# A change to a kernel

A Trainium2 kernel in Tile. Each change is traced through the code before it is run; then its result is given, and at the end why.

## The inputs

From the reference program:

~~~python
D_MODEL = 1024
BATCH = 1
SEQ = 512
DEPTH = 2
GRID_W = 64
CTX_LEN = 256
RMS_EPS = 1e-6
N_MOD = 6
RWKV_HEADS = 8
RWKV_HEAD_DIM = 64
RWKV_DIM = RWKV_HEADS * RWKV_HEAD_DIM
RWKV_DECAY_LORA = 64
RWKV_ICLR_LORA = 64
RWKV_GATE_LORA = 160
RWKV_LNX_EPS = 64e-5
GDN_HEADS = 4
GDN_HEAD_DIM = 128
GDN_DIM = GDN_HEADS * GDN_HEAD_DIM
GDN_CONV_W = 5
GDN_CHUNK = 64
ATTN_Q_HEADS = 8
ATTN_KV_HEADS = 2
ATTN_GROUP = ATTN_Q_HEADS // ATTN_KV_HEADS
ATTN_HEAD_DIM = 64
ATTN_Q_DIM = ATTN_Q_HEADS * ATTN_HEAD_DIM
ATTN_KV_DIM = ATTN_KV_HEADS * ATTN_HEAD_DIM
ATTN_BLOCK = 128
ROPE_THETA = 10000.0
N_BRANCH = 3
FFN_HIDDEN = -(-8 * D_MODEL // (3 * 256)) * 256
IN_SIZES = (3 * RWKV_DIM, 3 * GDN_DIM, GDN_DIM, ATTN_Q_DIM, 2 * ATTN_KV_DIM)
IN_DIM = 3 * RWKV_DIM + 4 * GDN_DIM + ATTN_Q_DIM + 2 * ATTN_KV_DIM
IN_SPLIT_POINTS = (3 * RWKV_DIM, 3 * RWKV_DIM + 3 * GDN_DIM, 3 * RWKV_DIM + 4 * GDN_DIM, 3 * RWKV_DIM + 4 * GDN_DIM + ATTN_Q_DIM)
~~~

The reference program's inputs, by name, type and shape:

~~~text
x: float32 [1, 512, 1024]
c: float32 [1, 1024]
ctx: float32 [1, 256, 1024]
c_ctx: float32 [1024]
ada_w: float32 [2, 1024, 6144]
ada_b: float32 [2, 6144]
norm1: float32 [2, 1024]
norm2: float32 [2, 1024]
w_in: float32 [2, 1024, 4352]
rwkv_mu_x: float32 [2, 3, 1024]
rwkv_mu_rkv: float32 [2, 3, 512]
rwkv_w0: float32 [2, 2, 512]
rwkv_w1: float32 [2, 2, 1024, 64]
rwkv_w2: float32 [2, 2, 64, 512]
rwkv_a0: float32 [2, 2, 512]
rwkv_a1: float32 [2, 2, 1024, 64]
rwkv_a2: float32 [2, 2, 64, 512]
rwkv_g1: float32 [2, 1024, 160]
rwkv_g2: float32 [2, 160, 512]
rwkv_k_k: float32 [2, 512]
rwkv_k_a: float32 [2, 512]
rwkv_r_k: float32 [2, 8, 64]
rwkv_lnx_w: float32 [2, 512]
rwkv_lnx_b: float32 [2, 512]
gdn_conv: float32 [2, 1536, 5]
gdn_w_alpha: float32 [2, 2, 1024, 4]
gdn_dt_bias: float32 [2, 2, 4]
gdn_A_log: float32 [2, 2, 4]
gdn_w_beta: float32 [2, 2, 1024, 4]
gdn_norm: float32 [2, 128]
attn_q_norm: float32 [2, 64]
attn_k_norm: float32 [2, 64]
w_up_a: float32 [2, 512, 1024]
w_up_b: float32 [2, 512, 1024]
w_up_c: float32 [2, 512, 1024]
w_gate: float32 [2, 1024, 3072]
b_gate: float32 [2, 3072]
w_out: float32 [2, 1024, 1024]
ffn_w1: float32 [2, 1024, 2816]
ffn_w3: float32 [2, 1024, 2816]
ffn_w2: float32 [2, 2816, 1024]
final_norm: float32 [1024]
~~~

## The kernel

This version passes the check below. Parts that the changes do not touch are left out, as marked.

~~~python
import math
import numpy as np
import concourse.bass as bass
import concourse.tile as tile
from concourse import mybir
F32 = mybir.dt.float32
F32R = mybir.dt.float32r
AF = mybir.ActivationFunctionType
ALU = mybir.AluOpType
AX = mybir.AxisListType
D = 1024
KT = 8
DEPTH = 2
TC, TL = 256, 512
# ... lines 15 to 24 left out
PV = {}
# ... lines 26 to 49 left out
NCO = _c
# ... lines 51 to 53 left out
def constants():
# ... lines 55 to 79 left out
    row, col = tt // GRID_W, tt % GRID_W
# ... lines 81 to 96 left out
    cb = np.zeros((128, 5))
# ... lines 98 to 104 left out
def tiles_of(w):
    L, K, M = w.shape
    return w.reshape(L, K // 128, 128, M // 128, 128).transpose(0, 3, 2, 1, 4)
def layout(i):
# ... lines 109 to 117 left out
    for nm, key in (("win", "w_in"), ("wg", "w_gate"), ("wa", "w_up_a"), ("wb", "w_up_b"), ("wc", "w_up_c"),
                    ("wo", "w_out"), ("f1", "ffn_w1"), ("f3", "ffn_w3"), ("f2", "ffn_w2")):
# ... lines 120 to 142 left out
    for nm in ("k_k", "k_a", "r_k", "lnx_w", "lnx_b"):
# ... lines 144 to 151 left out
    for nm in ("dt_bias", "A_log"):
        b, _ = PV[nm]
# ... lines 154 to 159 left out
class Prog:
# ... lines 161 to 167 left out
    def pv(self, name, i=0):
        o, _ = PV[name]
        return self.P[:, o + i:o + i + 1]
    def co(self, name, lo=0, hi=None):
        o, w = CO[name]
        return self.C[:, o + lo:o + (w if hi is None else hi)]
# ... lines 174 to 180 left out
    def load_w(self, src, kt=KT):
# ... lines 182 to 184 left out
    def mm3(self, ps, wh, wl, xh, xl, first=True, last=True):
        nc = self.nc
        nc.tensor.matmul(ps, wh, xh, start=first, stop=False)
        nc.tensor.matmul(ps, wh, xl, start=False, stop=False)
        nc.tensor.matmul(ps, wl, xh, start=False, stop=last)
    def psd(self, seg):
        n = TL if seg == "L" else TC
        return self.pp.tile([128, n], F32, name="d" + seg, tag="d" + seg, bufs=2 if seg == "L" else 1)
# ... lines 193 to 200 left out
    def build(self):
        nc, tc, A = self.nc, self.tc, self.A
        pool = lambda name, bufs=1, **k: tc.tile_pool(name=name, bufs=bufs, **k)
        with pool("cst") as cst, pool("wp", 2) as wp, pool("pp", 2, space=bass.MemoryType.PSUM) as pp, \
                pool("dr", space=bass.MemoryType.DRAM) as dr, pool("hp") as hp, pool("sb", 2) as sb:
            self.cst, self.wp, self.pp, self.dr, self.hp, self.sb = cst, wp, pp, dr, hp, sb
            C = cst.tile([128, NCO], F32, name="C")
# ... lines 208 to 237 left out
    def ada(self, l, n, pool, tag, bufs=2):
        nc, A = self.nc, self.A
        ps = self.pp.tile([128, 512], F32, name="adaps", tag=tag, bufs=2)
# ... lines 241 to 249 left out
        nc.scalar.copy(sb, ps)
        mp = self.pp.tile([128, 4, 2], F32, name="adamp", tag=tag, bufs=2)
        for m in range(4):
            nc.tensor.matmul(mp[:, m, :], sb[:, 128 * m:128 * m + 128], self.co("sel2"), start=True, stop=True)
        ob, _ = PV["ada_b"]
        b = self.Ps[l][:, ob + 4 * n:ob + 4 * n + 4].unsqueeze(2).to_broadcast([128, 4, 2])
        nc.vector.tensor_tensor(self.MODs[l][:, 4 * n:4 * n + 4, :], mp, b, ALU.add)
    def scale_vec(self, l, name, which, normname):
        nc = self.nc
        g = self.cst.tile([128, 8, 2], F32, name=f"{name}{l}")
        o, _ = PV[normname]
        nb = self.Ps[l][:, o:o + 8].unsqueeze(2).to_broadcast([128, 8, 2])
        nc.vector.scalar_tensor_tensor(g, self.MODs[l][:, 8 * which:8 * which + 8, :], 1.0, nb, ALU.add, ALU.mult)
        return g
    def rstd_from(self, dst, ps, scale, eps, post=None):
        nc = self.nc
        nc.scalar.activation(dst, ps, AF.Ln, bias=eps, scale=scale)
        nc.scalar.activation(dst, dst, AF.Exp, scale=-0.5, bias=post if post is not None else 0.0)
    def norm(self, x, n, gain, shift, hi, lo, pool, col):
        nc = self.nc
        seg = "L" if n == TL else "C"
        ps = self.psd(seg)
        for k in range(KT):
            sq = pool.tile([128, n], F32, name="sq", tag="nt" + seg)
            nc.scalar.activation(sq, x(k), AF.Square)
            nc.tensor.matmul(ps, self.co("ones"), sq, start=(k == 0), stop=(k == KT - 1))
        rs = pool.tile([128, n], F32, name="rs", tag="nr" + seg, bufs=1)
        self.rstd_from(rs, ps, 1.0 / D, self.co("cb", 0, 1))
        for k in range(KT):
            t = pool.tile([128, n], F32, name="nt", tag="nt" + seg)
            nc.vector.tensor_tensor(t, x(k), rs, ALU.mult)
            nc.vector.tensor_scalar(t, t, gain[:, k, col:col + 1], shift[:, k, col:col + 1], ALU.mult, ALU.add)
            nc.scalar.copy(hi[:, k, :], t)
            nc.gpsimd.tensor_tensor(lo[:, k, :], t, hi[:, k, :].bitcast(F32), ALU.subtract)
    def htiles(self, what):
        return {s: (self.hp.tile([128, KT, n], F32R, name=what + "h", tag="hh" + s),
                    self.hp.tile([128, KT, n], F32R, name=what + "l", tag="hl" + s)) for s, n in (("L", TL), ("C", TC))}
    def norm1(self, l, x, pool):
        G1 = self.scale_vec(l, "G1", 1, "norm1")
        self.h = self.htiles("h")
        for s, n, col in (("C", TC, 1), ("L", TL, 0)):
            xt = x[s]
            self.norm(lambda k: xt[:, k, :], n, G1, self.MODs[l][:, 0:8, :], self.h[s][0], self.h[s][1], pool, col)
    def layer(self):
        nc, tc, l = self.nc, self.tc, self.l
        self.segs = ["L"] if self.last else ["L", "C"]
        self.S12 = ["C", "L"]
        self.yd = {b: self.dr.tile([128, 4, T], F32, name=f"y{b}{l}") for b in "abc"}
        self.gd = self.dr.tile([128, 4, T], F32, name=f"g{l}")
        self.zd = self.dr.tile([128, 4, T], F32, name=f"z{l}")
        self.td = self.dr.tile([128, 24, T], F32, name=f"t{l}")
        self.hbg = self.sb.tile([128, 24], F32, name="hb", tag="hb")
        o, _ = PV["b_gate"]
# ... lines 303 to 307 left out
        with pool("sx") as self.sx:
            with pool("sl") as self.sc:
                self.lora_g()
                self.gdn_scalars()
            with pool("sa") as self.sc:
                self.attention()
            if self.stop("attn"):
                return
# ... lines 316 to 321 stand in the diff
                    u()
                for p in range(2):
                    self.units = (g_tiles(1) if p == 0 else []) + z_tiles(p)
                    if p == 1:
                        self.units += gates[:6]
                        del gates[:6]
                    self.g_begin(p)
                    n = -(-len(self.units) // 6)
                    for grp in (("C", 0), ("L", 0), ("L", 1)):
# ... lines 331 to 337 left out
        with pool("sr") as self.sc:
            self.R = {j: {} for j in range(4)}
# ... lines 340 to 343 left out
            for j in range(4):
# ... lines 345 to 350 left out
                for grp in (("C", 0), ("L", 0), ("L", 1)):
# ... lines 352 to 359 left out
    def zt(self, nm, n=TL):
        return self.sb.tile([128, TL], F32, name=nm, tag="z", bufs=4)[:, :n]
    def page(self, seg, name, tag="p", bufs=1):
        n = TL if seg == "L" else TC
        return self.sc.tile([128, n], F32, name=name, tag=tag + seg, bufs=bufs)
# ... lines 365 to 370 left out
    def gate(self, m):
# ... lines 372 to 374 left out
        for s in self.segs:
            n = TL if s == "L" else TC
            t = self.zt("tg", n)
            nc.scalar.activation(t, pg[s], AF.Tanh, bias=self.hbg[:, m:m + 1], scale=0.5)
            t0 = TC if s == "L" else 0
            nc.sync.dma_start(self.td[:, m, t0:t0 + n], t)
    def shifted(self, ps, n, width, scale, rows=128, prow=0):
# ... lines 382 to 385 left out
        nc.scalar.activation(up[:rows, width:width + n], ps[prow:prow + rows], AF.Copy, scale=scale)
        return up
    def lora(self, c0, w, mi):
        nc, sc = self.nc, self.sc
        mo, _ = PV["mu_x"]
        wt = self.wp.tile([128, 8, 128], F32, name="l1w", tag="wst")
        nc.sync.dma_start(wt[:, :, 0:w], self.A["l1"][self.l][:, :, c0:c0 + w])
        wm = self.wp.tile([128, 8, 128], F32, name="l1m", tag="wst")
        nw = 128 if w == 128 else 32
        mub = self.P[:, mo + 8 * mi:mo + 8 * mi + 8].unsqueeze(2).to_broadcast([128, 8, nw])
        if w == 128:
            nc.vector.tensor_tensor(wm, wt, mub, ALU.mult)
            nc.vector.tensor_tensor(wt, wt, wm, ALU.subtract)
            return wt, wm
        nc.vector.tensor_tensor(wm[:, :, 32:64], wt[:, :, 0:32], mub, ALU.mult)
        nc.vector.tensor_tensor(wm[:, :, 0:32], wt[:, :, 0:32], wm[:, :, 32:64], ALU.subtract)
        nc.vector.tensor_copy(wm[:, :, 64:128], wt[:, :, 32:96])
        return wm
    def mixed(self, s, psq, up, rows=128):
# ... lines 405 to 408 left out
        return z
    def lora_dense(self, wq, wm, segs):
        wh, wl = self.split(wm[:])
        ps = self.dense(wh, wl, self.h, segs)
        up = {s: self.shifted(ps[s], TL if s == "L" else TC, 1, 0.5) for s in segs}
        wh, wl = self.split(wq[:])
# ... lines 415 to 421 stand in the diff
        for s in self.S12:
            n = TL if s == "L" else TC
            self.gdn_rows(s, n, ps[s])
            if s not in self.segs:
                continue
            z = self.mixed(s, ps, self.shifted(ps[s], n, 1, 0.5, 32, 32), 32)
            nc.scalar.activation(z[0:32], z[0:32], AF.Tanh, scale=0.5)
            nc.vector.tensor_scalar(z[0:32], z[0:32], 0.5, 0.5, ALU.mult, ALU.add)
            g = sc.tile([128, n], F32R, name="ghx" + s, bufs=1)
            nc.scalar.copy(g[0:32], z[0:32])
            nc.vector.tensor_tensor(g[32:64], z[0:32], g[0:32].bitcast(F32), ALU.subtract)
            nc.scalar.copy(g[64:96], z[0:32])
            gh["x", s] = g
        wq, wm = self.lora(256, 128, 2)
        psq, up = self.lora_dense(wq, wm, self.segs)
        for s in self.segs:
            n = TL if s == "L" else TC
            z = self.mixed(s, psq, up[s])
            nc.scalar.activation(z, z, AF.Tanh, scale=0.5)
# ... lines 441 to 443 left out
            nc.scalar.copy(g, z)
            nc.gpsimd.tensor_tensor(gl, z, g[:].bitcast(F32), ALU.subtract)
            gh["g", s] = (g, gl)
        for j in range(4):
            g2 = self.g2_weights(j)
            for s in self.segs:
                n = TL if s == "L" else TC
                ps = self.psd(s)
                self.mm3(ps, g2[0], g2[1], *gh["g", s], True, False)
                nc.tensor.matmul(ps, g2[2], gh["x", s][0:96], start=False, stop=True)
                z = self.zt("gj", n)
                nc.scalar.copy(z, ps)
                t0 = TC if s == "L" else 0
                nc.sync.dma_start(self.gd[:, j, t0:t0 + n], z)
    def lora_wa(self):
        nc, l, sc = self.nc, self.l, self.sc
        self.hid = {}
        for i, what in enumerate("wa"):
# ... lines 462 to 474 left out
        o, _ = PV["w0"]
        nc.vector.tensor_scalar(self.hb2, self.P[:, o:o + 16], 0.5, None, ALU.mult)
    def r_tile(self, j, ti):
        nc, A, l = self.nc, self.A, self.l
        mo, _ = PV["mu_rkv"]
        nm = "rkv"[ti]
        segs = self.segs if nm == "r" else self.S12
        wh, wl = self.load_w(A["win"][l, 4 * ti + j])
        ps = self.dense(wh, wl, self.h, segs)
# ... lines 484 to 487 left out
        for s in segs:
# ... lines 489 to 492 left out
            t = self.page(s, nm, bufs=7)
# ... lines 494 to 509 left out
    def r_begin(self, j):
        nc, A, l, sc, R = self.nc, self.A, self.l, self.sc, self.R[j]
# ... lines 512 to 514 left out
        self.S = sc.tile([128, 2, 64], F32, name="S", tag="S", bufs=3)
# ... lines 516 to 522 left out
    def inverse(self, MT):
        nc, sc, pp = self.nc, self.sc, self.pp
# ... lines 525 to 531 left out
        L, X = i1("Lm", 272), i1("X", 272)
# ... lines 533 to 554 left out
        for o in range(2):
            W = sc.tile([128, 16, 2, 16], F32, name="W", tag="i2", bufs=6)
            src = sq(X).rearrange("p i j -> p j i") if o == 0 else sq(X)
# ... lines 558 to 576 left out
        TT = sc.tile([128, 8, 64], F32, name="TT", tag="TT", bufs=2)
        nc.vector.tensor_tensor(TT, mm(Y2, XB2), XB2, ALU.add)
        return TT
    def r_group(self, j, seg, g):
        nc, l, sc, pp = self.nc, self.l, self.sc, self.pp
        outs = seg in self.segs
        final = seg == "L" and g == 1
        base = (lambda d: 0) if seg == "C" else (lambda d: 256 * (g if d == 0 else 1 - g))
        K = {nm: self.R[j].get((nm, seg)) for nm in ("r", "k", "v", "kk", "o", "ks")}
        rows = lambda h: slice(64 * h, 64 * h + 64)
# ... lines 587 to 589 left out
        e2 = lambda nm: sc.tile([128, 2, 256], F32, name=nm, tag="e2", bufs=4)
        cs, aa = e2("cs"), e2("aa")
        for d in range(2):
            ps = pp.tile([128, 2, 256], F32, name="lps", tag="sp", bufs=2)
            for i, nm in enumerate("wa"):
                hid = self.hid[nm, seg][rows(d), base(d):base(d) + 256]
                nc.tensor.matmul(ps[:, i, :], self.wa2[rows(d), i, :], hid, start=True, stop=True)
            for i, dst in enumerate((cs, aa)):
                src = ps[:, i, :] if d == 0 else ps[:, i, ::-1]
                nc.scalar.activation(dst[:, d, :], src, AF.Tanh, bias=self.hb2[:, 8 * i + 4 * d + j:8 * i + 4 * d + j + 1], scale=0.5)
# ... lines 600 to 604 left out
        c4 = lambda ap: ap.rearrange("p (c t) -> p c t", t=64)
        nc.scalar.activation(EC[:, :, :, 1:65], cs[:].rearrange("p d (c t) -> p d c t", t=64), AF.Exp, scale=-KAPPA)
        EL = sc.tile([128, 2, 4], F32, name="EL", tag="EL", bufs=2)
        nc.gpsimd.tensor_copy(EL, EC[:, :, :, 64])
        Ei = e2("Ei")
        nc.scalar.activation(Ei, cs, AF.Exp, scale=KAPPA)
        kd = e2("kd")
        nc.vector.tensor_scalar(kd, aa, self.ka2[:, 0:1], self.ka2[:, 1:2], ALU.mult, ALU.add)
        AR = sc.tile([128, 2, 4, 2, 64], F32, name="AR", tag="AR", bufs=2)
        BK = sc.tile([128, 2, 9, 64], F32, name="BK", tag="BK", bufs=1)
        for d in range(2):
            nc.vector.tensor_tensor(kd[:, d, :], kd[:, d, :], sl(K["k"], d), ALU.mult)
            nc.vector.scalar_tensor_tensor(aa[:, d, :], aa[:, d, :], 1.0, sl(K["kk"], d), ALU.add, ALU.mult)
            nc.vector.tensor_tensor(AR[:, d, :, 0, :], c4(sl(K["kk"], d)), EC[:, d, :, 0:64], ALU.mult)
            if outs:
                nc.vector.tensor_tensor(AR[:, d, :, 1, :], c4(sl(K["r"], d)), EC[:, d, :, 1:65], ALU.mult)
                ks = sl(K["ks"], d)
                if (seg == "C" and d == 0) or (seg == "L" and g == 0):
# ... lines 623 to 631 left out
        MT = sc.tile([128, 4, 2, 64], F32, name="MT", tag="MT", bufs=1)
        LK = sc.tile([128, 4, 2, 64], F32, name="LK", tag="LK", bufs=2)
        INC = sc.tile([128, 2, 4, 2, 64], F32, name="INC", tag="INC", bufs=2)
        na = 2 if outs else 1
        bc = lambda nm, r: self.co(nm)[r].unsqueeze(1).to_broadcast([r.stop - r.start, 4, 64])
        for s2 in range(0, 4, 2):
            for h in range(2):
                ps = pp.tile([128, 4, 128], F32, name="aps", tag="sp", bufs=2)
                for st in (s2, s2 + 1):
                    for d in range(2):
                        nc.tensor.matmul(ps[:, 2 * (st - s2) + d, 0:64 * na], bk(h, d, st),
                                         AR[rows(h), d, st, 0:na].rearrange("p a t -> p (a t)"), start=True, stop=True)
                m = lambda ap: ap.rearrange("p a b t -> p (a b) t")
                nc.vector.tensor_tensor(m(MT[rows(1 - h), s2:s2 + 2]), ps[rows(1 - h), :, 0:64], bc("mS", rows(1 - h)), ALU.mult)
                nc.vector.tensor_tensor(m(LK[rows(h), s2:s2 + 2]), ps[rows(h), :, 0:64], bc("mS", rows(h)), ALU.mult)
                if outs:
                    nc.vector.tensor_tensor(m(INC[:, h, s2:s2 + 2]), ps[:, :, 64:128], bc("mI", slice(0, 128)), ALU.mult)
        BT = sc.tile([128, 2, 8, 64], F32, name="BT", tag="BT", bufs=2)
        for h in range(2):
            ps = pp.tile([128, 8, 64], F32, name="tps", tag="sp", bufs=2)
            for c in range(8):
                nc.tensor.transpose(ps[:, c, :], bk(h, c // 4, c % 4), self.co("ident")[rows(h), rows(h)])
            nc.scalar.copy(BT[:, h], ps)
        UV = sc.tile([128, 4, 2, 2, 64], F32, name="UV", tag="UV", bufs=2)
        vr = sc.tile([128, 256], F32, name="vr", tag="vr", bufs=1)
        nc.gpsimd.tensor_copy(vr, sl(K["v"], 1))
        for d in range(2):
            ps = pp.tile([128, 4, 128], F32, name="tpv", tag="sp", bufs=2)
            src = sl(K["v"], 0) if d == 0 else vr
            for c in range(4):
                nc.tensor.transpose(ps[0:64, c, :], src[:, 64 * c:64 * c + 64], self.co("ident"))
            for h in range(2):
                nc.scalar.copy(UV[rows(h), :, d, h, :], ps[0:64, :, rows(h)])
        TT = self.inverse(MT[:].rearrange("p s d t -> p (s d) t"))
        for st in range(4):
            S = self.S
# ... lines 668 to 676 stand in the diff
            for d in range(2):
                for h in range(2):
                    r = rows(1 - h)
                    nc.tensor.matmul(U[r, d, :], TT[r, 2 * st + d, :], Xs[r, d, :], start=True, stop=True)
            nc.scalar.copy(UV[rows(1), st, :, 0, :], U[rows(1)])
            nc.vector.tensor_copy(UV[rows(0), st, :, 1, :], U[rows(0)])
            if not (final and st == 3):
                SP = pp.tile([128, 2, 64], F32, name="SP", tag="ch")
                for d in range(2):
                    for h in range(2):
                        nc.tensor.matmul(SP[rows(h), d, :], BT[:, h, 4 * d + st, :], UV[:, st, d, h, :], start=True, stop=True)
                S2 = sc.tile([128, 2, 64], F32, name="S", tag="S", bufs=3)
                nc.vector.tensor_tensor(S2, SP, S, ALU.add)
                for d in range(2):
                    nc.vector.tensor_scalar(S2[:, d, :], S2[:, d, :], EL[:, d, st:st + 1], None, ALU.mult)
                self.S = S2
            if outs:
# ... lines 694 to 702 stand in the diff
                    if first:
                        nc.scalar.copy(dst, O[:, d, :])
                    else:
                        nc.vector.tensor_tensor(dst, O[:, d, :], dst, ALU.add)
    def r_out(self, j):
        nc, l, sc, A = self.nc, self.l, self.sc, self.A
        brk = sc.tile([128, 128], F32, name="brk", tag="brk", bufs=1)
        nc.vector.tensor_scalar(brk, self.co("bo"), self.pv("r_k", j), None, ALU.mult)
        for s in self.segs:
            n = TL if s == "L" else TC
            o = self.R[j]["o", s]
            self.dump(f"o{j}{s}{l}", o)
            t0 = TC if s == "L" else 0
            ps = self.psd(s)
            nc.tensor.matmul(ps, self.co("bo64"), o, start=True, stop=True)
            nc.vector.tensor_tensor(o, o, ps, ALU.subtract)
            sq = self.zt("osq", n)
            nc.scalar.activation(sq, o, AF.Square)
            ps2 = self.psd(s)
            nc.tensor.matmul(ps2, self.co("bo64"), sq, start=True, stop=True)
            rs = self.zt("ors", n)
            self.rstd_from(rs, ps2, 1.0, self.co("cb", 1, 2))
            nc.vector.tensor_tensor(o, o, rs, ALU.mult)
            nc.vector.tensor_scalar(o, o, self.pv("lnx_w", j), self.pv("lnx_b", j), ALU.mult, ALU.add)
            ks = self.R[j]["ks", s]
            nc.gpsimd.tensor_tensor(ks, ks, self.R[j]["r", s], ALU.mult)
            ps3 = self.psd(s)
            nc.tensor.matmul(ps3, brk, ks, start=True, stop=True)
            bv = self.zt("bv", n)
            nc.vector.tensor_tensor(bv, ps3, self.R[j]["v", s], ALU.mult)
            nc.gpsimd.tensor_tensor(o, o, bv, ALU.add)
            nc.sync.dma_start(self.yd["a"][:, j, t0:t0 + n], o)
    def g2_weights(self, j):
# ... lines 736 to 740 left out
        lo = self.sc.tile([128, 128], F32R, name="g2l", tag="g2l", bufs=2)
        nc.scalar.copy(h[:, 0, :], wa[:, 0, :])
        nc.gpsimd.tensor_tensor(lo, wa[:, 0, :], h[:, 0, :].bitcast(F32), ALU.subtract)
        nc.scalar.copy(h[0:32, 1, :], wa[0:32, 1, :])
        nc.scalar.copy(h[32:64, 1, :], wa[0:32, 1, :])
        nc.vector.tensor_tensor(h[64:96, 1, :], wa[0:32, 1, :], h[0:32, 1, :].bitcast(F32), ALU.subtract)
        return h[:, 0, :], lo, h[0:96, 1, :]
# ... lines 748 to 754 stand in the diff
        y = self.zt("gy")
        nc.scalar.activation(y[r, :n], ps[r], AF.Identity, bias=self.pv("dt_bias")[r])
        e = self.zt("ge")
        nc.scalar.activation(e[r, :n], y[r, :n], AF.Abs)
        nc.scalar.activation(e[r, :n], e[r, :n], AF.Exp, scale=-1.0)
        nc.scalar.activation(e[r, :n], e[r, :n], AF.Ln, bias=self.co("cb", 3, 4)[r])
        nc.vector.scalar_tensor_tensor(e[r, :n], y[r, :n], 0.0, e[r, :n], ALU.max, ALU.add)
        ea = self.sb.tile([128, 1], F32, name="ea", tag="ea")
# ... lines 763 to 771 stand in the diff
        def select(out, h, typ, mov):
            for d in range(2):
# ... lines 774 to 782 stand in the diff
                    for d in range(2):
                        nc.tensor.matmul(ps[64 * d:64 * d + 64, c0 + c, i, :], R[r, 64 * c:64 * c + 64],
                                         self.co("x16")[r, 8 * d:8 * d + 8], start=True, stop=True)
            nc.vector.tensor_copy(GL[r, c0:c0 + nch], self.GC[s][r, 63::64])
        small = lambda nm: self.sx.tile([128, 12, 4], F32, name=nm, bufs=1)
        self.gcT, self.btT, self.eg, self.nbe, self.ekl = (small(x) for x in ("gcT", "btT", "eg", "nbe", "ekl"))
        nc.vector.tensor_copy(self.gcT, ps[:, :, 0, 0:4])
        nc.vector.tensor_copy(self.btT, ps[:, :, 1, 4:8])
        self.bth = small("bth")
        nc.vector.tensor_scalar(self.bth, self.btT, 0.5, None, ALU.mult)
        nc.scalar.activation(self.eg, self.gcT, AF.Exp)
        nc.vector.scalar_tensor_tensor(self.nbe, self.eg, -1.0, self.btT, ALU.mult, ALU.mult)
        ps2 = pp.tile([128, 12, 12], F32, name="glp", tag="sp", bufs=2)
        for h in range(4):
            select(ps2[:, h, :], h, 0, GL[r])
            for d in range(2):
                one = self.co("ident")[r, 64 + 32 * d + h:65 + 32 * d + h].to_broadcast([40, 128])
                nc.tensor.matmul(ps2[:, 4 + 2 * h + d, :], one, GL[r], start=True, stop=True)
        nc.vector.tensor_tensor(self.ekl, ps2[:, 0:4, :].rearrange("p h s -> p s h"), self.gcT, ALU.subtract)
        nc.scalar.activation(self.ekl, self.ekl, AF.Exp)
        self.egl = self.sx.tile([128, 8, 12], F32, name="egl", bufs=1)
        nc.scalar.activation(self.egl, ps2[:, 4:12, :], AF.Exp)
    def g_tile(self, p, hh, typ):
        nc, A, l, sc, G = self.nc, self.A, self.l, self.sc, self.G[p]
# ... lines 807 to 812 stand in the diff
                G["kq", hh, s] = sc.tile([128, n // 64, 2, 64], F32, name="KQ", tag="KQ" + s, bufs=4 if s == "L" else 3)
        segs = self.S12 if nm in "kv" else self.segs
        wh, wl = self.load_w(A["win"][l, 12 + 4 * typ + h])
        ps = self.dense(wh, wl, self.h, segs)
        for s in segs:
            n = TL if s == "L" else TC
            up = self.shifted(ps[s], n, 2, 1.0)
            tap = lambda i: self.P[:, co + (4 * typ + h) * 5 + i:co + (4 * typ + h) * 5 + i + 1]
            a = self.zt("ca", n)
            nc.vector.tensor_scalar(a, up[:, 0:n], tap(0), None, ALU.mult)
            for i in range(1, 5):
                nc.vector.scalar_tensor_tensor(a, up[:, i:i + n], tap(i), a, ALU.mult, ALU.add)
            t = self.zt("ct", n)
            nc.scalar.activation(t, a, AF.Tanh, scale=0.5)
            if nm == "v":
# ... lines 828 to 840 stand in the diff
        pz = self.dense(wh, wl, self.h, self.segs)
        for s in self.segs:
            n = TL if s == "L" else TC
            t = self.zt("gz", n)
            nc.scalar.activation(t, pz[s], AF.Tanh, scale=0.5)
            nc.vector.scalar_tensor_tensor(t, t, 1.0, pz[s], ALU.add, ALU.mult)
            t0 = TC if s == "L" else 0
            nc.sync.dma_start(self.zd[:, h, t0:t0 + n], t)
    def g_begin(self, p):
        sc = self.sc
        for s in self.segs:
            self.G[p]["o", s] = sc.tile([128, 2, TL if s == "L" else TC], F32, name="go", tag="go" + s, bufs=1)
        self.S = sc.tile([128, 2, 2, 128], F32, name="GS", tag="GS", bufs=2)
        self.nc.gpsimd.memset(self.S, 0.0)
    def g_group(self, p, seg, g):
        nc, l, sc, pp = self.nc, self.l, self.sc, self.pp
        outs = seg in self.segs
        final = seg == "L" and g == 1
        s0 = 0 if seg == "C" else 4 + 4 * g
# ... lines 860 to 924 stand in the diff
                                               VB[:, hh, st, :], ALU.mult, ALU.add)
            U = pp.tile([128, 2, 128], F32, name="GU", tag="ch")
            for hh in range(2):
                for d in range(2):
                    r = rows(d)
# ... lines 930 to 973 stand in the diff
        nc.vector.tensor_scalar(gn, self.pv("gdn_norm"), 0.5, None, ALU.mult)
        for hh in range(2):
            for s in self.segs:
                n = TL if s == "L" else TC
                o = self.G[p]["o", s][:, hh, :]
                sq = self.zt("yq", n)
                nc.scalar.activation(sq, o, AF.Square)
                ps = self.psd(s)
                nc.tensor.matmul(ps, self.co("ones"), sq, start=True, stop=True)
                self.rstd_from(sq, ps, 1.0 / 128, self.co("cb", 0, 1))
# ... lines 984 to 987 left out
    def attention(self):
        nc, A, l, pp = self.nc, self.A, self.l, self.pp
        sa = self.sc
        if True:
# ... lines 992 to 994 left out
            for i, nm in enumerate(("cos", "sin")):
                o, w = CO[nm]
                nc.sync.dma_start(rope[:, i, :], A["co"][:, o:o + w])
            rows = lambda h: slice(64 * h, 64 * h + 64)
            def normed(ps, s, gain, dst):
                n = TL if s == "L" else TC
                zt = lambda nm: self.zt(nm, n)
                sq = zt("aq")
                nc.scalar.copy(dst, ps)
                nc.scalar.activation(sq, ps, AF.Square)
                pn = self.pp.tile([128, 512], F32, name="pn", tag="sp", bufs=2)[:, :n]
                nc.tensor.matmul(pn, self.co("bo64"), sq, start=True, stop=True)
                self.rstd_from(sq, pn, 1.0, self.co("cb", 0, 1))
                if s == "C":
                    nc.vector.scalar_tensor_tensor(dst, dst, gain, sq, ALU.mult, ALU.mult)
                    return
                q = zt("an")
                nc.vector.scalar_tensor_tensor(q, dst, gain, sq, ALU.mult, ALU.mult)
                pr = self.pp.tile([128, 512], F32, name="pr", tag="sp", bufs=2)
                nc.tensor.matmul(pr, self.co("rot"), q, start=True, stop=True)
                nc.gpsimd.tensor_tensor(dst, q, rope[:, 0, :], ALU.mult)
                t = zt("at")
                nc.vector.tensor_tensor(t, pr, rope[:, 1, :], ALU.mult)
                nc.vector.tensor_tensor(dst, dst, t, ALU.add)
            tok = {"C": slice(0, TC), "L": slice(TC, T)}
# ... lines 1020 to 1025 left out
            for kv in range(2):
                k1 = sa.tile([128, T], F32R, name=f"k1{kv}", bufs=1)
                k2 = sa.tile([65, T], F32R, name=f"k2{kv}", bufs=1)
                for h in range(2):
                    nc.scalar.copy(k1[rows(h)], kall[rows(kv)])
                nc.vector.tensor_tensor(k2[0:64], kall[rows(kv)], k1[rows(kv)].bitcast(F32), ALU.subtract)
                nc.scalar.activation(k2[64:65], kall[0:1], AF.Copy, scale=0.0, bias=1.0)
                K1.append(k1)
                K2.append(k2)
# ... lines 1035 to 1037 left out
            for s in self.S12:
                nc.scalar.copy(vall[:, tok[s]], ps[s])
            Vh = sa.tile([128, 6, 2, 3, 64], F32R, name="Vh", bufs=1)
            Vl = sa.tile([128, 6, 2, 3, 64], F32R, name="Vl", bufs=1)
            on = self.co("ones")[:, 0:64].unsqueeze(1).to_broadcast([128, 12, 64])
# ... lines 1043 to 1045 left out
            for lo, hi in ((0, 4), (4, 6)):
                pt = pp.tile([128, 4, 128], F32, name="vtp", tag="sp", bufs=2)
                for c in range(lo, hi):
                    nc.tensor.transpose(pt[:, c - lo, :], vall[:, 128 * c:128 * c + 128], self.co("ident"))
                src = pt[:, 0:hi - lo, :].rearrange("p c (k d) -> p c k d", d=64)
# ... lines 1051 to 1060 left out
            def ready(hp, h, s):
# ... lines 1062 to 1071 left out
                for qt in range(n // 128):
                    parts = [("L", 0, 512), ("C", 512, 768)] if nk == 6 else [("C", 0, 256)]
                    for i, (sg, a, b) in enumerate(parts):
                        sp = self.psd(sg)
# ... lines 1076 to 1082 left out
                    nc.tensor.matmul(pm[:, 128 * qt:128 * qt + 128], mx[:, qt:qt + 1], self.co("ident"), start=True, stop=True)
                nc.scalar.activation(q2[64:65], pm[:, :n], AF.Copy, scale=-1.0)
                yield q1, q2
            def attend(hp, h, s, q1, q2, other):
# ... lines 1087 to 1092 left out
                for c in range(nk):
                    kc = slice(128 * c, 128 * c + 128)
                    sp = pp.tile([128, 512], F32, name="st", tag="sp", bufs=2)[:, :n]
# ... lines 1096 to 1126 left out
    def tail(self):
# ... lines 1128 to 1131 left out
        S2 = self.MOD[:, 24:32, :]
# ... lines 1133 to 1228 left out
                    nc.tensor.matmul(ps, self.co("ones"), sq, start=(k == 0), stop=(k == KT - 1))
# ... lines 1230 to 1235 left out
def kernel(**inputs):
# ... lines 1237 to 1240 left out
    A = {k[3:]: nc.dram_tensor(k, v.shape, F32, kind="ExternalInput").ap() for k, v in arrays.items()}
# ... lines 1242 to 1247 left out
~~~

## The check

Each version is built for the chip and then run in the instruction-level simulator with its race detector on. The run must end, and the outputs must be finite and agree with the reference within bounds. A version can fail by a data race, a semaphore race, a deadlock, NaN or inf, wrong values, a read of memory that it has not written, or a refusal by the build. The simulator fills memory that was never written with NaN and refuses most reads of bytes that still belong to an earlier tile. Tile gives a tile its slot at its first write; tiles of one tag take their slots in the order in which the code first writes them, while other ready work may be reordered; a deadlock over slots is found when the kernel is built.

## Change 1, to the kernel above

~~~diff
--- before.py
+++ after.py
@@ -316,6 +316,7 @@
             gates = [lambda m=m: self.gate(m) for m in range(24)]
             with pool("sg") as self.sc:
                 self.G = {0: {}, 1: {}}
+                self.g_norms = []
                 g_tiles = lambda p: [lambda p=p, hh=hh, t=t: self.g_tile(p, hh, t) for hh in range(2) for t in (1, 0, 2)]
                 z_tiles = lambda p: [lambda h=2 * p + hh: self.z_tile(h) for hh in range(2)]
                 for u in g_tiles(0):
@@ -415,7 +416,7 @@
         return self.dense(wh, wl, self.h, segs), up
     def lora_g(self):
         nc, A, l, sc = self.nc, self.A, self.l, self.sc
-        self.GC, self.BR, gh = {}, {}, {}
+        self.GC, self.BR, self.rw, self.re, gh = {}, {}, {}, {}, {}
         wm = self.lora(384, 96, 2)
         wh, wl = self.split(wm[:])
         ps = self.dense(wh, wl, self.h, self.S12)
@@ -668,9 +669,9 @@
             X = pp.tile([128, 2, 64], F32, name="Xp", tag="ch")
             for d in range(2):
                 for h in range(2):
-                    o = X[rows(1 - h), d, :]
-                    nc.tensor.matmul(o, AR[rows(h), d, st, 0, :], S[rows(h), d, :], start=True, stop=False)
-                    nc.tensor.matmul(o, LK[rows(h), st, d, :], UV[rows(h), st, d, h, :], start=False, stop=True)
+                    nc.tensor.matmul(X[rows(1 - h), d, :], LK[rows(h), st, d, :], UV[rows(h), st, d, h, :], start=True, stop=False)
+                for h in range(2):
+                    nc.tensor.matmul(X[rows(1 - h), d, :], AR[rows(h), d, st, 0, :], S[rows(h), d, :], start=False, stop=True)
             Xs = sc.tile([128, 2, 64], F32, name="Xs", tag="Xs", bufs=2)
             nc.vector.tensor_copy(Xs, X)
             U = pp.tile([128, 2, 64], F32, name="Up", tag="ch")
@@ -694,9 +695,9 @@
                 O = pp.tile([128, 2, 64], F32, name="Op", tag="ch")
                 for d in range(2):
                     for h in range(2):
-                        o = O[rows(h), d, :]
-                        nc.tensor.matmul(o, UV[:, st, d, h, :], INC[:, h, st, d, :], start=True, stop=False)
-                        nc.tensor.matmul(o, S[rows(h), d, :], AR[rows(h), d, st, 1, :], start=False, stop=True)
+                        nc.tensor.matmul(O[rows(h), d, :], S[rows(h), d, :], AR[rows(h), d, st, 1, :], start=True, stop=False)
+                    for h in range(2):
+                        nc.tensor.matmul(O[rows(h), d, :], UV[:, st, d, h, :], INC[:, h, st, d, :], start=False, stop=True)
                 for d in range(2):
                     dst = sl(K["o"], d)[:, 64 * st:64 * st + 64]
                     first = g == 0 if seg == "L" else st < 2
@@ -748,7 +749,7 @@
     def gdn_rows(self, s, n, ps):
         nc, sc = self.nc, self.sc
         r, ra, rb = slice(64, 104), slice(64, 96), slice(96, 104)
-        BR = self.sx.tile([128, n], F32, name="br" + s, bufs=1)
+        BR = sc.tile([128, n], F32, name="br" + s, bufs=1)
         nc.scalar.activation(BR[ra], ps[ra], AF.Tanh, scale=0.5)
         nc.scalar.activation(BR[rb], ps[rb, ::-1], AF.Tanh, scale=0.5)
         nc.vector.tensor_scalar(BR[r], BR[r], 0.5, 0.5, ALU.mult, ALU.add)
@@ -763,9 +764,18 @@
         nc.scalar.activation(ea, self.pv("A_log"), AF.Exp)
         for rr, src in ((ra, e[ra, :n]), (rb, e[rb, :n][:, ::-1])):
             nc.vector.tensor_scalar(y[rr, :n], src, ea[rr], -1.0, ALU.mult, ALU.mult)
-        GC = self.sx.tile([128, n], F32, name="gc" + s, bufs=1)
+        GC = sc.tile([128, n], F32, name="gc" + s, bufs=1)
         nc.vector.tensor_tensor_scan(GC[r], self.co("rm")[r, :n], y[r, :n], 0.0, ALU.mult, ALU.add)
         self.GC[s], self.BR[s] = GC, BR
+        nc.scalar.activation(e[r, :n], GC[r], AF.Exp)
+        self.rw[s] = self.dr.tile([2, 2, 2, 2, n], F32, name=f"rw{s}{self.l}")
+        self.re[s] = self.dr.tile([2, 2, 2, n], F32, name=f"re{s}{self.l}")
+        for d in range(2):
+            for p in range(2):
+                i = 64 + 32 * d + 2 * p
+                nc.sync.dma_start(self.rw[s][d, p, 0], GC[i:i + 2])
+                nc.sync.dma_start(self.rw[s][d, p, 1], BR[i + 4:i + 6])
+                nc.sync.dma_start(self.re[s][p, d], e[i:i + 2, :n])
     def gdn_scalars(self):
         nc, A, sc, pp, l = self.nc, self.A, self.sc, self.pp, self.l
         r = slice(64, 104)
@@ -774,9 +784,8 @@
                 i = 64 + 32 * d + 4 * typ + h
                 one = self.co("ident")[r, i:i + 1].to_broadcast([40, 64])
                 nc.tensor.matmul(out[64 * d:64 * d + 64], one, mov, start=True, stop=True)
-        self.select = select
         ps = pp.tile([128, 12, 2, 8], F32, name="tsp", tag="sp", bufs=2)
-        GL = self.sx.tile([128, 12], F32, name="GL", bufs=1)
+        GL = sc.tile([128, 12], F32, name="GL", bufs=1)
         for s, c0, nch in (("C", 0, 4), ("L", 4, 8)):
             for c in range(nch):
                 for i, R in enumerate((self.GC[s], self.BR[s])):
@@ -807,6 +816,7 @@
         co, _ = PV["conv"]
         h = 2 * p + hh
         nm = "qkv"[typ]
+        later = []
         if nm == "k":
             for s in self.S12:
                 n = TL if s == "L" else TC
@@ -828,13 +838,19 @@
                 v = G["v", hh, s] = self.page(s, "gv", tag="gv", bufs=4)
                 nc.vector.scalar_tensor_tensor(v, t, 1.0, a, ALU.add, ALU.mult)
                 continue
-            nc.vector.scalar_tensor_tensor(a, t, 1.0, a, ALU.add, ALU.mult)
-            nc.scalar.activation(t, a, AF.Square)
-            pn = self.psd(s)
-            nc.tensor.matmul(pn, self.co("ones"), t, start=True, stop=True)
-            self.rstd_from(t, pn, 0.25, self.co("cb", 0, 1), self.co("cb", 2, 3) if nm == "q" else self.co("cb", 4, 5))
             c4 = lambda t: t.rearrange("p (c t) -> p c t", t=64)
-            nc.vector.tensor_tensor(G["kq", hh, s][:, :, 1 - typ, :], c4(a), c4(t), ALU.mult)
+            dst = G["kq", hh, s][:, :, 1 - typ, :]
+            nc.vector.scalar_tensor_tensor(dst, c4(t), 1.0, c4(a), ALU.add, ALU.mult)
+            nc.scalar.activation(c4(t), dst, AF.Square)
+            later.append((s, n, dst, t))
+        for f in self.g_norms:
+            f()
+        self.g_norms = [lambda x=x: self.g_norm(nm, *x) for x in later]
+    def g_norm(self, nm, s, n, dst, t):
+        pn = self.psd(s)
+        self.nc.tensor.matmul(pn, self.co("ones"), t, start=True, stop=True)
+        self.rstd_from(t, pn, 0.25, self.co("cb", 0, 1), self.co("cb", 2, 3) if nm == "q" else self.co("cb", 4, 5))
+        self.nc.vector.tensor_tensor(dst, dst, t.rearrange("p (c t) -> p c t", t=64), ALU.mult)
     def z_tile(self, h):
         nc, A = self.nc, self.A
         wh, wl = self.load_w(A["win"][self.l, 24 + h])
@@ -860,65 +876,69 @@
         rows = lambda d: slice(64 * d, 64 * d + 64)
         base = lambda d: 0 if seg == "C" else 256 * (g if d == 0 else 1 - g)
         na = 2 if outs else 1
-        kq, vv = {}, {}
+        rv = lambda ap, d: ap if d == 0 else ap[:, ::-1, ::-1]
+        o = 0 if seg == "C" else 256 * g
+        gb = sc.tile([128, 2, 2, 256], F32, name="gb", tag="gb", bufs=2)
+        for d in range(2):
+            nc.sync.dma_start(gb[rows(d)].rearrange("p a h t -> p (a h) t"), self.rw[seg][d, p, :, :, o:o + 256].rearrange("a h t -> (a h) t").unsqueeze(0).to_broadcast([64, 4, 256]))
+        c4 = lambda t: t.rearrange("p (c t) -> p c t", t=64)
+        kq, vv, kc = {}, {}, {}
         for hh in range(2):
-            c0 = base(0) // 64
-            kq[hh, 0] = self.G[p]["kq", hh, seg][:, c0:c0 + 4]
-            vv[hh, 0] = self.G[p]["v", hh, seg][:, base(0):base(0) + 256]
-            kr = sc.tile([128, 4, 2, 64], F32, name="kr", tag="kr", bufs=4)
-            c1 = base(1) // 64
-            nc.gpsimd.tensor_copy(kr[:, :, 0:na], self.G[p]["kq", hh, seg][:, c1:c1 + 4, 0:na][:, ::-1, :, ::-1])
-            kq[hh, 1] = kr
-            vr = sc.tile([128, 256], F32, name="gvr", tag="gvr", bufs=2)
-            nc.gpsimd.tensor_copy(vr, self.G[p]["v", hh, seg][:, base(1):base(1) + 256][:, ::-1])
-            vv[hh, 1] = vr
-        gb = [pp.tile([128, 2, 4, 64], F32, name="gb", tag="sp", bufs=2) for _ in range(2)]
-        for typ, R in enumerate((self.GC[seg], self.BR[seg])):
-            o = 0 if seg == "C" else 256 * g
+            for d in range(2):
+                c0 = base(d) // 64
+                kq[hh, d] = self.G[p]["kq", hh, seg][:, c0:c0 + 4]
+                vv[hh, d] = c4(self.G[p]["v", hh, seg][:, base(d):base(d) + 256])
+        if outs:
+            qe = sc.tile([128, 2, 2, 256], F32, name="qe", tag="qe", bufs=2)
+            nc.sync.dma_start(qe[:].rearrange("p a h t -> p (a h) t"), self.re[seg][p, :, :, o:o + 256].rearrange("a h t -> (a h) t").unsqueeze(0).to_broadcast([128, 4, 256]))
             for hh in range(2):
-                self.select(gb[typ][:, hh], 2 * p + hh, typ, R[64:104, o:o + 256])
-        e2 = lambda nm: sc.tile([128, 2, 4, 64], F32, name=nm, tag="e2", bufs=2)
+                for d in range(2):
+                    nc.gpsimd.tensor_tensor(c4(qe[:, d, hh]), c4(qe[:, d, hh]), rv(kq[hh, d][:, :, 1, :], d), ALU.mult)
+        for hh in range(2):
+            kc[hh] = sc.tile([128, 4, 2, 64], F32, name="kc", tag="kc", bufs=4)
+            nc.scalar.copy(kc[hh][:, :, 0], kq[hh, 0][:, :, 0, :])
+            nc.scalar.copy(kc[hh][:, :, 1], rv(kq[hh, 1][:, :, 0, :], 1))
         sv = lambda t, n: t[:, s0:s0 + 4, 2 * p:2 * p + 2].rearrange("p s h -> p h s").unsqueeze(3).to_broadcast([128, 2, 4, n])
-        f3 = lambda t: t[:].rearrange("p h s t -> p (h s) t")
-        df = e2("df")
-        nc.vector.tensor_tensor(df, gb[0], sv(self.gcT, 64), ALU.subtract)
+        df, F = (gb[:, i].rearrange("p h (s t) -> p h s t", t=64) for i in range(2))
+        f3 = lambda t: t.rearrange("p h s t -> p (h s) t")
+        mask = lambda nm: self.co(nm).unsqueeze(1).to_broadcast([128, 8, 64])
+        nc.vector.tensor_tensor(df, df, sv(self.gcT, 64), ALU.subtract)
         nc.vector.tensor_scalar(df, df, 0.0, None, ALU.min)
         nc.scalar.activation(df, df, AF.Exp)
-        F = e2("F")
-        nc.gpsimd.tensor_tensor(f3(F), f3(df), self.co("nmS").unsqueeze(1).to_broadcast([128, 8, 64]), ALU.mult)
-        nc.vector.tensor_tensor(F, gb[1], F, ALU.mult)
-        MT = sc.tile([128, 2, 4, 64], F32, name="GMT", tag="MT", bufs=1)
-        AT = sc.tile([128, 2, 4, 64], F32, name="AT", tag="LK", bufs=2)
+        nc.vector.tensor_tensor(F, F, df, ALU.mult)
+        nc.gpsimd.tensor_tensor(f3(F), f3(F), mask("nmS"), ALU.mult)
         if outs:
-            nc.gpsimd.tensor_tensor(f3(df), f3(df), self.co("mI").unsqueeze(1).to_broadcast([128, 8, 64]), ALU.mult)
+            nc.gpsimd.tensor_tensor(f3(df), f3(df), mask("mI"), ALU.mult)
+        MT, AT = F, df
         for hh in range(2):
-            ps = pp.tile([128, 4, 128], F32, name="kkp", tag="sp", bufs=2)
+            ps = pp.tile([128, 4, 2, 64], F32, name="kkp", tag="sp", bufs=2)
             for st in range(4):
                 for d in range(2):
-                    nc.tensor.matmul(ps[rows(d), st, 0:64 * na], kq[hh, d][:, st, 0, :],
-                                     (kq[hh, 0][:, st, 0:na].rearrange("p a t -> p (a t)") if d==0 else self.G[p]['kq',hh,seg][:, base(1)//64+3-st, 0:na, ::-1]), start=True, stop=True)
-            nc.vector.tensor_tensor(MT[:, hh], ps[:, :, 0:64], F[:, hh], ALU.mult)
+                    c = st if d == 0 else 3 - st
+                    mv = kq[hh, d][:, c, 0:na]
+                    nc.tensor.matmul(ps[rows(d), st, 0:na], kc[hh][:, st, d], mv if d == 0 else mv[:, :, ::-1], start=True, stop=True)
+            nc.vector.tensor_tensor(MT[:, hh], ps[:, :, 0], F[:, hh], ALU.mult)
             if outs:
-                nc.vector.tensor_tensor(AT[:, hh], ps[:, :, 64:128], df[:, hh], ALU.mult)
+                nc.vector.tensor_tensor(AT[:, hh], ps[:, :, 1], df[:, hh], ALU.mult)
         KD = sc.tile([128, 2, 4, 128], F32, name="KD", tag="BT", bufs=2)
         VB = sc.tile([128, 2, 4, 128], F32, name="VB", tag="UV", bufs=2)
         for hh in range(2):
             h = 2 * p + hh
-            for dst, sca, src in ((KD, self.ekl, lambda d, st: kq[hh, d][:, st, 0, :]),
-                                  (VB, self.bth, lambda d, st: vv[hh, d][:, 64 * st:64 * st + 64])):
-                for d in range(2):
-                    ps = pp.tile([128, 4, 128], F32, name="gtp", tag="sp", bufs=2)
-                    for st in range(4):
-                        nc.tensor.transpose(ps[0:64, st, :], src(d, st), self.co("ident"))
-                    b = sca[rows(d), s0:s0 + 4, h:h + 1].to_broadcast([64, 4, 128])
-                    nc.vector.tensor_tensor(dst[rows(d), hh], ps[0:64], b, ALU.mult)
-        TT = self.inverse(MT[:].rearrange("p h s t -> p (h s) t"))
+            vc = sc.tile([128, 4, 2, 64], F32, name="vc", tag="vc", bufs=1)
+            for d in range(2):
+                nc.gpsimd.tensor_copy(vc[:, :, d], rv(vv[hh, d], d))
+            for dst, sca, src in ((KD, self.ekl, kc[hh]), (VB, self.bth, vc)):
+                ps = pp.tile([128, 4, 128], F32, name="gtp", tag="sp", bufs=2)
+                for st in range(4):
+                    nc.tensor.transpose(ps[:, st, :], src[:, st].rearrange("p d t -> p (d t)"), self.co("ident"))
+                nc.vector.tensor_tensor(dst[:, hh], ps, sca[:, s0:s0 + 4, h:h + 1].to_broadcast([128, 4, 128]), ALU.mult)
+        TT = self.inverse(f3(MT))
         for st in range(4):
             S = self.S
             KS = pp.tile([128, 2, 128], F32, name="KS", tag="ch")
             for hh in range(2):
                 for d in range(2):
-                    nc.tensor.matmul(KS[rows(d), hh, :], kq[hh, d][:, st, 0, :], S[:, d, hh, :], start=True, stop=True)
+                    nc.tensor.matmul(KS[rows(d), hh, :], kc[hh][:, st, d], S[:, d, hh, :], start=True, stop=True)
             X = sc.tile([128, 2, 128], F32, name="GX", tag="GX", bufs=4)
             for hh in range(2):
                 nc.vector.scalar_tensor_tensor(X[:, hh], KS[:, hh], self.nbe[:, s0 + st, 2 * p + hh:2 * p + hh + 1],
@@ -930,44 +950,34 @@
                     nc.tensor.matmul(U[r, hh, :], TT[r, 4 * hh + st, :], X[r, hh, :], start=True, stop=True)
             Us = sc.tile([128, 2, 128], F32, name="GUs", tag="GX", bufs=4)
             nc.scalar.copy(Us, U)
-            if not (final and st == 3):
+            go = not (final and st == 3)
+            if go:
                 S2 = sc.tile([128, 2, 2, 128], F32, name="GS", tag="GS", bufs=2)
-                for d in range(2):
-                    SP = pp.tile([128, 2, 128], F32, name="GSP", tag="ch")
+            for d in range(2):
+                ps = pp.tile([128, 2, 192], F32, name="GSO", tag="ch")
+                if outs:
                     for hh in range(2):
-                        nc.tensor.matmul(SP[:, hh, :], KD[rows(d), hh, st, :], Us[rows(d), hh, :], start=True, stop=True)
+                        nc.tensor.matmul(ps[:, hh, 128:192], S[:, d, hh, :], qe[:, d, hh, 64 * st:64 * st + 64], start=True, stop=False)
+                        nc.tensor.matmul(ps[:, hh, 128:192], Us[rows(d), hh, :], AT[rows(d), hh, st, :], start=False, stop=True)
+                if go:
+                    for hh in range(2):
+                        nc.tensor.matmul(ps[:, hh, 0:128], KD[rows(d), hh, st, :], Us[rows(d), hh, :], start=True, stop=True)
                     for hh in range(2):
                         i = 2 * (2 * p + hh) + d
                         nc.vector.scalar_tensor_tensor(S2[:, d, hh, :], S[:, d, hh, :], self.egl[:, i, s0 + st:s0 + st + 1],
-                                                       SP[:, hh, :], ALU.mult, ALU.add)
-                self.S = S2
-            if outs:
-                QS = pp.tile([128, 2, 128], F32, name="QS", tag="ch")
-                for hh in range(2):
-                    for d in range(2):
-                        nc.tensor.matmul(QS[rows(d), hh, :], kq[hh, d][:, st, 1, :], S[:, d, hh, :], start=True, stop=True)
-                Qs = sc.tile([128, 2, 128], F32, name="GQs", tag="GX", bufs=4)
-                for hh in range(2):
-                    nc.scalar.activation(Qs[:, hh], QS[:, hh], AF.Copy, scale=self.eg[:, s0 + st, 2 * p + hh:2 * p + hh + 1])
-                AU = pp.tile([128, 2, 128], F32, name="AU", tag="ch")
-                for hh in range(2):
-                    for d in range(2):
-                        r = rows(d)
-                        nc.tensor.matmul(AU[r, hh, :], AT[r, hh, st, :], Us[r, hh, :], start=True, stop=True)
-                nc.vector.tensor_tensor(Qs, AU, Qs, ALU.add)
-                OT = pp.tile([128, 2, 128], F32, name="OT", tag="ch")
-                for hh in range(2):
-                    nc.tensor.transpose(OT[:, hh, :], Qs[:, hh, :], self.co("ident"))
-                for d in range(2):
+                                                       ps[:, hh, 0:128], ALU.mult, ALU.add)
+                if outs:
                     a = base(d) + (64 * st if d == 0 else 192 - 64 * st)
                     dst = self.G[p]["o", seg][:, :, a:a + 64]
                     if d == 1:
                         dst = dst[:, :, ::-1]
                     first = g == 0 if seg == "L" else st < 2
                     if first:
-                        nc.scalar.copy(dst, OT[:, :, rows(d)])
+                        nc.scalar.copy(dst, ps[:, :, 128:192])
                     else:
-                        nc.vector.tensor_tensor(dst, OT[:, :, rows(d)], dst, ALU.add)
+                        nc.vector.tensor_tensor(dst, ps[:, :, 128:192], dst, ALU.add)
+            if go:
+                self.S = S2
     def g_out(self, p):
         nc, l, sc, A = self.nc, self.l, self.sc, self.A
         gn = self.sb.tile([128, 1], F32, name="gn", tag="gn")
~~~

### Trace

1. Hunks in order.
- a. `self.g_norms = []` in pool "sg".
- b. dicts `rw`, `re`.
- c. r_group X: LK·UV first for both h (start), then AR·S (stop); PSUM tag "ch".
- d. r_group O: S·AR first, then UV·INC; tag "ch".
- e. BR, GC, GL move from pool sx to sc ("sl"); new Exp of GC into e; DRAM tiles rw [2,2,2,2,n], re [2,2,2,n]; 12 DMAs per segment; `self.select` dropped.
- f. g_tile: normalisation deferred through `later`/`g_norms`; holds tiles t of tag "z" (bufs=4); psd tags dL/dC.
- g. g_group: SBUF gb and qe by broadcast DMA; kc, vc; MT, AT alias gb; 128-wide transposes; merged PSUM tile GSO [128,2,192].

2. Hunk c. X is [128,2,64] fp32, 512 B, one bank. For d=0: h=0 starts partitions 64-127, h=1 starts partitions 0-63. Does the second start clear the first group's bits? The Trainium skill, PSUM page, says a first matmul clears only the quadrants it writes; these are disjoint. d=1 starts in the same quadrants only after d=0 has stopped. The bits are sound.

3. Hunk c, row tiles. h=0 reads rows 0-63 and h=1 rows 64-127: two row tiles, one bank, but quadrants 2-3 against 0-1. Each quadrant pair only ever gets one row tile. No conflict here.

4. Hunk d. O[rows(h)]: S·AR has K=64 at rows(h), output rows(h); UV·INC has K=128. Sequence for d=0: h0 K64, h1 K64, h0 K128, h1 K128. The two 64-row tiles write different quadrants. A full-row matmul uses all row groups, so it is no second row tile beside a 64-row one. Starts precede accumulates per quadrant; closed.

5. Hunk e, memory. y is rewritten from e, then `activation(e[r,:n], GC[r], Exp)` overwrites rows 64-103, all written by the scan. i = 64, 66, 96, 98; GC[i:i+2] reaches row 99, BR[i+4:i+6] row 103, inside r. These match select's `64 + 32*d + 4*typ + h` with h = 2p+hh. GC, BR and GL are last read in gdn_scalars, inside "sl"; the only later reader, `self.select` in g_group, is removed. rw is indexed [d,p] at write and read, re [p,d] at write and `re[seg][p]` at read. Consistent.

6. Hunk f, flush order. Types run (1,0,2) = k, q, v. k defers; q flushes k and defers; v hits `continue`, leaves `later` empty, then flushes q. The last call per p is v, so no norm of that p is pending at its g_group. The lambda closes over `nm` of its own call, which never changes. Values: dst = (t+1)·a, t = dst², then dst·rstd, as before.

7. Hunk f, slots of tag "z", four slots. Layer 0, segments C then L. k tile first-writes a1, t1, a2, t2. a1 and a2 are released after the dst op. t1 and t2 stay until g_norm. q tile (segs L, C): a3, t3 take the two free slots. a4 needs a slot: a3 frees after its dst op, so a4 enters. t4 needs a slot while t1, t2, t3, a4 are live. a4 frees only after the op reading t4. t3 waits for v's flush. So t1 or t2 must free, through g_norm(k), written later in the code.

8. Can g_norm(k) run ahead of t4? It is other work and may be reordered if it gets slots. It needs `pn = self.psd(s)`. For C, tag dC has bufs=1, held by q's dense ps["C"] until `shifted` copies it out; that copy comes before a4, which is already written, so dC is free. pn(C) follows q's ps in tag order and precedes v's. It then runs matmul, Ln, Exp, multiply, using no new z tile, and t1 is released. t4 gets the slot. No cycle in k→q.

9. q→v: t3(L), t4(C) held; v writes a5, t5 (C), both released after the gv op, then a6, t6. Needs two free slots at most; two remain. Tag order on dL (bufs=2): v's ps L, then pn L; fine. In the interleaved units other z users (z_tile, gate) take short-lived tiles; the interleave lines 331-337 are left out. With k pending, two slots remain free; `shifted` uses a tag not shown.

10. Hunk g, gb. Source rw[d,p,:,:,o:o+256] → (a h) merge with strides 2n, n: legal; partition step 0 on the DRAM source, a source may repeat. Row d=1 data is already time-reversed in GC, offset 256·g as before. df = gb[:,0], F = gb[:,1]; F·df·nmS equals the old product; F reads df before the mI mask is applied, ordered by the WAR edge. MT/AT in place are elementwise. AT is written only if outs and read only if outs.

11. qe. exp(GC) broadcast over 128 partitions times q reversed in chunk and token: chunk st of d=1 is chunk 3-st reversed, matching the old kr. In the last layer, segment C has outs false; the q half of KQ is unwritten and `0:na` avoids it, kc reads only index 0.

12. Transposes. src[:,st] is [128,(d t)=128]; output rows 64d+t, scaled by ekl/bth rows laid out by d. Matches old dst[rows(d)]. ps [128,4,128] is 2048 B, one bank.

13. GSO: 2·192·4 = 1536 B, one bank. Per d: hh0 start (cols 128:192), accumulate, hh1 start, accumulate, then single start/stop matmuls into 0:128. Each group closes before the next start; starts clear bits, not data. Value: Sᵀ(q·e^gc) + Usᵀ·AT gives [v,t], equal to the old transpose of Qs+AU. One tile per d means one row tile (rows(d)) per bank, mixed with full-row matmuls.

14. Readers of GSO: VectorE on 0:128, ScalarE copy or VectorE add on 128:192, same bank. Tile serialises different engines within one tensor's bank. S is read by the d loop before `self.S = S2`; GS bufs=2 holds S and S2.

15. kkp: ps[rows(d)] with K=128, column tiles only. Moving operand mv[:, :, ::-1] equals the form of the old d=1 expression, also used for d=0 unreversed as 3-D. Output [64,na,64] fine.

16. Space. sg gains gb 4 KiB×2, qe 4 KiB×2, kc 2 KiB×4, vc 2 KiB = 26 KiB; loses kr 8, gvr 2, e2 4, MT 2, LK 4 = 20 KiB. sx loses br and gc 6 KiB. Net near zero there; sl gains what sx loses. The total cannot be formed.

17. Weighing. No certain fault is found. The riskiest new access is the z-slot pinch of step 7, closed by step 8: `pn = self.psd(s)` obtains dC after `shifted` frees it, provided the scheduler moves g_norm ahead. Next come the reordered row-tile matmuls of hunk c, closed by disjoint quadrants. The forecast is a pass, with a slot deadlock the main alternative.

Verdict before the run: it passes the check (chance of passing: 62 in 100).

### Result

The version passed the check.

## Why change 1 passed

A near version failed with a data race:

~~~text
PsumBankConflict: PSUM bank conflict (core 0): PE WRITE(GSP_3595) and the earlier PE WRITE(GSP_3595) both use PSUM bank 5, partitions 0-31, and nothing orders them: the earlier instruction is PE instruction #1734 and engine PE is only synchronized with PE instructions through #1729. PSUM collision: two Tensor Engine matmuls from different row tiles (stationary operands at SBUF partitions 0 and 64, tiling mode 64x128) write the same PSUM bank quadrant (partitions 0-127 and 0-127) without ordering. The PE array runs different row tiles of one tiling mode concurrently; on trn2 this is NRT error 1004 (PSUM_COLLISION) at 4 or more fp32 columns per matmul and silently wrong sums at 1-2 columns.
[cut]
~~~

From that version to this one (the hunks that bear on the fault; one other is left out):

~~~diff
--- before.py
+++ after.py
@@ -951,23 +951,21 @@
             Us = sc.tile([128, 2, 128], F32, name="GUs", tag="GX", bufs=4)
             nc.scalar.copy(Us, U)
-            if not (final and st == 3):
+            go = not (final and st == 3)
+            if go:
                 S2 = sc.tile([128, 2, 2, 128], F32, name="GS", tag="GS", bufs=2)
-                SP = pp.tile([128, 2, 2, 128], F32, name="GSP", tag="ch")
-                for d in range(2):
+            for d in range(2):
+                ps = pp.tile([128, 2, 192], F32, name="GSO", tag="ch")
+                if outs:
                     for hh in range(2):
-                        nc.tensor.matmul(SP[:, d, hh, :], KD[rows(d), hh, st, :], Us[rows(d), hh, :], start=True, stop=True)
-                for d in range(2):
+                        nc.tensor.matmul(ps[:, hh, 128:192], S[:, d, hh, :], qe[:, d, hh, 64 * st:64 * st + 64], start=True, stop=False)
+                        nc.tensor.matmul(ps[:, hh, 128:192], Us[rows(d), hh, :], AT[rows(d), hh, st, :], start=False, stop=True)
+                if go:
+                    for hh in range(2):
+                        nc.tensor.matmul(ps[:, hh, 0:128], KD[rows(d), hh, st, :], Us[rows(d), hh, :], start=True, stop=True)
                     for hh in range(2):
                         i = 2 * (2 * p + hh) + d
                         nc.vector.scalar_tensor_tensor(S2[:, d, hh, :], S[:, d, hh, :], self.egl[:, i, s0 + st:s0 + st + 1],
-                                                       SP[:, d, hh, :], ALU.mult, ALU.add)
-                self.S = S2
-            if outs:
-                OT = pp.tile([128, 2, 2, 64], F32, name="OT", tag="ch")
-                for hh in range(2):
-                    for d in range(2):
-                        nc.tensor.matmul(OT[:, hh, d], S[:, d, hh, :], qe[:, d, hh, 64 * st:64 * st + 64], start=True, stop=False)
-                        nc.tensor.matmul(OT[:, hh, d], Us[rows(d), hh, :], AT[rows(d), hh, st, :], start=False, stop=True)
-                for d in range(2):
+                                                       ps[:, hh, 0:128], ALU.mult, ALU.add)
+                if outs:
                     a = base(d) + (64 * st if d == 0 else 192 - 64 * st)
                     dst = self.G[p]["o", seg][:, :, a:a + 64]
~~~

The place most at risk is the state update in `g_group`. Its stationary operand `KD[rows(d), hh, st, :]` starts at SBUF partition 0 for d=0 and at partition 64 for d=1. These are two row tiles, and each writes all 128 output partitions.

The rule comes from the message: two row tiles of one tiling mode run concurrently and must not write the same bank quadrant unordered. The Trainium skill, "PSUM — Partial Sum Buffer", records the same collision as measured.

The near version declared one `SP = pp.tile([128, 2, 2, 128], ...)` outside the d loop. That is 2·2·128·4 = 2048 B per partition, exactly one bank, and both d wrote into it. The message names `GSP`, stationary partitions 0 and 64, mode 64x128 and output partitions 0-127 twice.

The passing version has `ps = pp.tile([128, 2, 192], F32, name="GSO", tag="ch")` inside `for d in range(2):`. Each tile is 1536 B, padded to a bank, and its 64-row matmuls all use one `rows(d)`. The original kernel was protected the same way, with `SP` declared per d.

The near version's `OT` also took `Us[rows(d), hh, :]` of both d into one bank. Whether that conflicts is not shown, since the printed part of the message names only `GSP`. The per-d tile removes that case as well.

The trace in hindsight. Step 13 decided it: "One tile per d means one row tile (rows(d)) per bank". Step 17 ranked the tag "z" slots first and left `GSO` out of its ranking, though the near run failed on the state-update matmuls that `GSO` now holds.

The pass settles three doubts for this build: no slot deadlock (steps 7-9), the space fits (step 16), and the broadcast DMAs and reversed operand are accepted (steps 10, 15). Steps 7-9 rested on the left-out tag of `shifted` and the left-out interleave loop. Step 16 had no total.

Step 3 closes by quadrant, as the message does. The PSUM page also quotes AWS barring different row tiles from one bank at the same time; only the simulator was run, so that case is not settled for the chip.

To carry over. When PSUM tiles are merged or moved out of a loop, list the start partition of each matmul's stationary operand and the quadrants it writes. Two 64-row tiles of one tiling mode that write the same bank quadrants without ordering conflict; separate PSUM tiles, as here, keep them apart.
